# A change to a kernel

A Trainium2 kernel in Tile. Each change is traced through the code before it is run; then its result is given, and at the end why.

## The inputs

From the reference program:

~~~python
D_MODEL = 1024
BATCH = 1
SEQ = 1024
DEPTH = 1
NSA_HEADS = 8
NSA_KV_GROUPS = 2
NSA_HEAD_DIM = 64
CMP_BLOCK = 32
CMP_STRIDE = 16
CMP_HIDDEN = 128
SEL_BLOCK = 64
SEL_TOPK = 8
WINDOW = 512
Q_BLOCK = 128
GLA_HEADS = 4
GLA_DK = 64
GLA_DV = 128
GLA_CHUNK = 64
GLA_LOWRANK = 16
GLA_TAU = 16.0
D_FF = 2816
EPS = 1e-6
NEG_INF = -1e30
FORCE = 1e9
NSA_Q_W = NSA_HEADS * NSA_HEAD_DIM
NSA_KV_W = NSA_KV_GROUPS * NSA_HEAD_DIM
GLA_K_W = GLA_HEADS * GLA_DK
GLA_V_W = GLA_HEADS * GLA_DV
D_MIX = NSA_Q_W + GLA_V_W
IN_SPLITS = (NSA_Q_W, NSA_KV_W, NSA_KV_W, NSA_KV_W, NSA_KV_W, NSA_KV_W, NSA_KV_W, NSA_HEADS * 3, GLA_K_W, GLA_K_W, GLA_V_W, GLA_V_W, GLA_LOWRANK)
D_IN_PROJ = sum(IN_SPLITS)
kernel_name = 'nsa_gla_macaron_hybrid'
_drawn_inputs = setup_inputs
def setup_inputs(seed: int = 0) -> dict:
    key = jax.random.key(seed)
    ks = jax.random.split(key, 24)
    f32 = jnp.float32
    def nrm(k, shape, scale):
        return jax.random.normal(k, shape, f32) * scale
    def gain(k, n):
        return 1.0 + 0.02 * jax.random.normal(k, (DEPTH, n), f32)
    L = DEPTH
    return {
        'x': nrm(ks[0], (BATCH, SEQ, D_MODEL), 1.0),
        'ffn1_norm': gain(ks[1], D_MODEL),
        'ffn1_w_gate': nrm(ks[2], (L, D_MODEL, D_FF), D_MODEL ** -0.5),
        'ffn1_w_up': nrm(ks[3], (L, D_MODEL, D_FF), D_MODEL ** -0.5),
        'ffn1_w_down': nrm(ks[4], (L, D_FF, D_MODEL), D_FF ** -0.5),
        'mix_norm': gain(ks[5], D_MODEL),
        'w_in': nrm(ks[6], (L, D_MODEL, D_IN_PROJ), D_MODEL ** -0.5),
        'nsa_pe_k': nrm(ks[7], (L, CMP_BLOCK, NSA_HEAD_DIM), 0.02),
        'nsa_w1_k': nrm(ks[8], (L, CMP_BLOCK * NSA_HEAD_DIM, CMP_HIDDEN), (CMP_BLOCK * NSA_HEAD_DIM) ** -0.5),
        'nsa_w2_k': nrm(ks[9], (L, CMP_HIDDEN, NSA_HEAD_DIM), CMP_HIDDEN ** -0.5),
        'nsa_pe_v': nrm(ks[10], (L, CMP_BLOCK, NSA_HEAD_DIM), 0.02),
        'nsa_w1_v': nrm(ks[11], (L, CMP_BLOCK * NSA_HEAD_DIM, CMP_HIDDEN), (CMP_BLOCK * NSA_HEAD_DIM) ** -0.5),
        'nsa_w2_v': nrm(ks[12], (L, CMP_HIDDEN, NSA_HEAD_DIM), CMP_HIDDEN ** -0.5),
        'gla_w_a2': nrm(ks[13], (L, GLA_LOWRANK, GLA_K_W), GLA_LOWRANK ** -0.5),
        'gla_b_a': nrm(ks[14], (L, GLA_K_W), 0.1),
        'gla_norm': gain(ks[15], GLA_DV),
        'w_out': nrm(ks[16], (L, D_MIX, D_MODEL), D_MIX ** -0.5),
        'ffn2_norm': gain(ks[17], D_MODEL),
        'ffn2_w_gate': nrm(ks[18], (L, D_MODEL, D_FF), D_MODEL ** -0.5),
        'ffn2_w_up': nrm(ks[19], (L, D_MODEL, D_FF), D_MODEL ** -0.5),
        'ffn2_w_down': nrm(ks[20], (L, D_FF, D_MODEL), D_FF ** -0.5),
        'final_norm': 1.0 + 0.02 * jax.random.normal(ks[21], (D_MODEL,), f32),
    }
def setup_inputs(seed=0):
    import zlib
    import numpy as np
    out = dict(_drawn_inputs(seed))
    spreads = {}
    factors = {'ffn1_norm': 5.148,
     'mix_norm': 3.223,
     'nsa_pe_k': 200.0,
     'nsa_pe_v': 200.0,
     'gla_b_a': 3.404,
     'gla_norm': 21.069,
     'ffn2_norm': 29.276,
     'final_norm': 20.714}
    for name, (base, spread) in spreads.items():
        noise = np.random.default_rng([zlib.crc32(name.encode()), seed]).standard_normal(out[name].shape)
        drawn = base * np.exp(spread * noise) if base else spread * noise
        out[name] = __import__('jax').numpy.asarray(drawn.astype(out[name].dtype))
    for name, factor in factors.items():
        out[name] = (out[name] * factor).astype(out[name].dtype)
    return out
~~~

## The kernel

This version passes the check below. Parts that the changes do not touch are left out, as marked.

~~~python
from contextlib import ExitStack
import concourse.bass as bass
import concourse.tile as tile
from concourse import mybir
F32 = mybir.dt.float32
R32 = mybir.dt.float32r
BF = mybir.dt.bfloat16
I32 = mybir.dt.int32
AF = mybir.ActivationFunctionType
OP = mybir.AluOpType
AX = mybir.AxisListType
PSUM = bass.MemoryType.PSUM
D = 1024
T = 1024
KT = 8
# ... lines 16 to 30 left out
class Layer:
    def __init__(self, ctx, tc, ins, out, dbg):
# ... lines 33 to 49 left out
        self.nbank = self.reserve = 0
# ... lines 51 to 70 left out
    def weight(self, i):
# ... lines 72 to 74 left out
        if any(w is self.wtile[i] for w, _ in self.wrest):
# ... lines 76 to 116 left out
    def pairs(self, j):
        if self.ring[j] is None:
# ... lines 119 to 124 left out
    def unring(self):
        for j, e in enumerate(self.ring):
# ... lines 127 to 136 left out
        return (self.ps if i < 4 else self.pp[1]).tile([128, 512], F32, name="bank", tag=f"b{i}")
    def bank(self):
        self.nbank += 1
        return self.one_bank(self.nbank % 3)
    def split(self, hi, lo, src):
        self.nc.scalar.activation(hi, src, AF.Copy)
        self.nc.vector.tensor_tensor(lo, src, hi.bitcast(F32), OP.subtract)
    def mm3(self, ps, w, x, first, last):
        mm = self.nc.tensor.matmul
        mm(ps, w[0], x[0], start=first, stop=False, skip_group_check=True)
        mm(ps, w[0], x[1], start=False, stop=False, skip_group_check=True)
        mm(ps, w[1], x[0], start=False, stop=last, skip_group_check=True)
# ... lines 149 to 156 left out
    def fetch(self, n=1):
        for _ in range(n):
# ... lines 159 to 161 left out
            if self.ring[self.away.get(i, i % 6)] is None and self.room(self.ringkind) < 2:
# ... lines 163 to 172 left out
    def settle(self):
        for w, raw in self.wrest:
            for j in range(2):
                self.nc.vector.tensor_tensor(w[j][:, 1], raw[:, j * 512:j * 512 + 512], w[j][:, 0].bitcast(F32), OP.subtract)
        self.wrest = []
    def squares(self, st, x, ts, k, eng, first="acc"):
# ... lines 179 to 182 left out
        elif n == 1 and first == "acc":
            sq = self.nt.tile([128, 512], F32, name="acc", bufs=1)
        else:
            sq = self.nt.tile([128, 512], F32, name=first if n == 1 else "sq")
# ... lines 187 to 197 left out
    def rms(self, st, bank=3):
        nc = self.nc
        sums = st["sums"]
        nt = sums[0].shape[1] // 128
        ss = (self.one_bank(bank) if isinstance(bank, int) else bank[0])[:, :nt]
        for i, sq in enumerate(sums):
            for tt in range(nt):
                nc.tensor.matmul(ss[:, tt:tt + 1], sq[:, tt * 128:tt * 128 + 128], self.ones, start=(i == 0 and tt == 0),
                                 stop=(i == len(sums) - 1 and tt == nt - 1), skip_group_check=True)
# ... lines 207 to 214 left out
        for tt in range(nt):
            nc.tensor.matmul(st["rb"][:, tt * 128:tt * 128 + 128], r[:, tt:tt + 1].to_broadcast([128, 128]),
                             self.ident, start=(tt == 0), stop=(tt == nt - 1), skip_group_check=True)
        yield
    def norm(self, st, x, h, which, half, bank=3, inplace=False, wait=0, pace=1):
# ... lines 220 to 226 left out
    def normed(self, rb, x, h, which, half, inplace=False, pace=1):
# ... lines 228 to 240 left out
    def halve(self, t, src):
        self.nc.scalar.activation(t[:, 0], src, AF.Copy)
        return lambda: self.nc.vector.tensor_tensor(t[:, 1], src, t[:, 0].bitcast(F32), OP.subtract)
    def lift(self, x, h, which, half, k):
# ... lines 245 to 247 left out
        nc.scalar.activation(hi, xk, AF.Copy, scale=gain)
        nc.vector.scalar_tensor_tensor(h[half][k][:, 1], xk, gain, hi.bitcast(F32), op0=OP.mult, op1=OP.subtract)
    def combine(self, x, B, std, pace=1):
        nc = self.nc
        lo, hi = slice(0, 512), slice(512, T)
        minus = lambda o, p, q: nc.vector.tensor_tensor(o, p, q, OP.subtract)
# ... lines 254 to 287 left out
    def ffn(self, w, B, rb, std, late, load, raws, hooks):
        nc = self.nc
        S, V, G, W, X, Y, Z, Q, L = [], {}, [], {}, {}, {}, {}, {}, {}
# ... lines 291 to 294 left out
        minus = lambda o, p, q: nc.vector.tensor_tensor(o, p, q, OP.subtract)
# ... lines 296 to 299 left out
        def sums(f, what):
# ... lines 301 to 305 left out
            for o, p, q, op in ((s1, a21, a22, OP.add), (s2, s1, a11, OP.subtract), (s3, a11, a21, OP.subtract)) \
                    if what else ((s4, a12, s2, OP.subtract),):
# ... lines 308 to 313 left out
        def ready(f, q, kinds):
# ... lines 315 to 321 left out
            def low():
                nc.vector.tensor_tensor(t[:, 1], a, t[:, 0].bitcast(F32), OP.subtract)
# ... lines 324 to 334 left out
        def product(f, q, b, bank, first, last, post=None, keep=False):
            def mm():
# ... lines 337 to 341 left out
                for k in range(4):
                    ks = slice(k * 128, k * 128 + 128)
                    self.mm3(ps, (wt[:, 0, ks], wt[:, 1, ks]), (bt[k][:, 0], bt[k][:, 1]), first and k == 0,
# ... lines 345 to 378 left out
        def plain(f, half):
            def gate():
                z, u = Q.pop((f, half))
                scale = None if half else rb()
                t0 = L[f][:, 0] if half else extra()[1][:, f % 2]
                t = self.nt.tile([128, 512], F32, name="acc", bufs=1) if half else t0
                if scale is not None:
                    z, u, p = *[self.nt.tile([128, 512], F32, name=n) for n in ("hf", "sq")], (z, u)
                    nc.vector.tensor_tensor(z, p[0], scale, OP.mult)
                nc.scalar.activation(t, z, AF.Tanh, scale=0.5)
                if scale is not None:
                    nc.vector.tensor_tensor(u, p[1], scale, OP.mult)
# ... lines 391 to 411 left out
        def strassen(f):
            def pair():
                if f not in X:
                    X[f], Y[f] = [self.one_bank((f - FT) % 2 * 2 + i) for i in range(2)]
                    partner(f)
                return X[f]
# ... lines 418 to 421 left out
            def p1():
                st["a"] = self.nt.tile([128, 512], F32, name="hf")
                snap(st["a"], X[f])
            def p2():
# ... lines 426 to 428 left out
                nc.scalar.activation(t, a, AF.Tanh, scale=0.5)
                todo.append([0, lambda: nc.vector.scalar_tensor_tensor(t, t, 1.0, a, op0=OP.add, op1=OP.mult)])
            def p6():
                snap(extra()[0][:, 0], X[f])
            def p5():
                snap(G[0][:, 1], X[f])
                todo.append([0, lambda: nc.vector.tensor_tensor(G[0][:, 1], Y[f], G[0][:, 1], OP.add)])
            def p3():
                z = X.pop(f)
                t = st["t1"] = self.nt.tile([128, 512], F32, name="acc", bufs=1)
                nc.scalar.activation(t, z, AF.Tanh, scale=0.5)
# ... lines 440 to 449 left out
            return {1: lambda: product(f, "A11", "11", pair, True, True, p1),
                    2: lambda: product(f, "A12", "21", z, True, True, p2),
# ... lines 452 to 458 left out
        row = lambda f, i: w[f, 2, :, i * 512:i * 512 + 512]
# ... lines 460 to 464 left out
        for j, p in enumerate(zip(twos(("w", 6), lambda k: row(HK + k, 1)), opnd(6), opnd(7))):
            r = [(("R", k), [w[k, 2]]) for k in range(2 * j, min(2 * j + 2, HK))]
            loads += [r[0], *p, *r[1:]]
        for j, p in enumerate(zip(twos(("w", 3), lambda k: row(HK + k, 0)), opnd(5), opnd(4))):
# ... lines 469 to 473 left out
        def stream(room, n=99):
            while loads and n and self.room("TA") > room and (len(have) < AHEAD2 or not room):
                key, srcs = loads.pop(0)
                t = have[key] = self.take("TA", "in", F32)
                for i, src in enumerate(srcs):
# ... lines 479 to 533 left out
        def second(q, k):
            one = q in (1, 6, 5, 3)
            half, og = {1: (0, 0), 2: (0, 0), 6: (0, 1), 7: (1, 1), 5: (1, 1), 4: (0, 1), 3: (1, 0)}[q]
            ts = slice(half * 512, half * 512 + 512)
            def mm(js, ks, cs=slice(0, 512)):
                if one not in banks:
                    banks[one] = [self.one_bank(i) for i in ((0, 1, 6, 7) if one else (2, 3, 4, 5))]
                for j in js:
                    for k in ks:
                        a, b, o = a2[q, k], b2[q, k], slice(j * 128, j * 128 + 128)
                        self.mm3(banks[one][j][:, cs], (a[:, 0, o], a[:, 1, o]), (b[:, 0, cs], b[:, 1, cs]),
# ... lines 545 to 549 left out
            def store(j, cs=slice(0, 512)):
                ot, tc = og * 4 + j, slice(ts.start + cs.start, ts.start + cs.stop)
                nc.vector.scalar_tensor_tensor(x_[0][:, ot, tc], banks[one][j][:, cs], 0.25, x_[0][:, ot, tc],
# ... lines 553 to 566 left out
            if k == HK - 1:
                for cs in hooks.get("parts", (slice(0, 512),)):
                    for j in range(4):
                        seq.append((("3", j), None, lambda j=j, cs=cs: mm((j,), last, cs),
                                    lambda j=j, cs=cs: store(j, cs)))
                seq.append((("3", 4), None, lambda: done(last), None))
        for half in range(2):
# ... lines 574 to 609 left out
        def step(i=None):
            n = at_[0]
            key, make = seq[n][:2]
            if make and key not in made:
                kinds = "TAR" if n < turn else "TA"
                if key[0] == "2":
                    if (i is None or n > i) and self.room("TA") < (6 if key[1] == 5 else 5):
                        return False
                    stream(7 if n >= turn else 4)
                elif i is not None and n > i and self.room(kinds) < 2 + self.reserve:
# ... lines 620 to 629 left out
        def go():
            for i, (key, _, mm, post) in enumerate(seq):
# ... lines 632 to 655 left out
    def fm(self, i, cols, h, half, often=2):
# ... lines 657 to 664 left out
    def tm(self, p, ws, n, h, i, ks=range(KT), first=True, last=True):
        half, ts = i // 4, slice(i % 4 * 128, i % 4 * 128 + 128)
        per = 1024 // n
        mm = self.nc.tensor.matmul
        for k in ks:
            c = k % per * n
            w = self.weight(ws + k // per)[c // 512]
            c = slice(c % 512, c % 512 + n)
            a, b = h[half][k][:, 0, ts], h[half][k][:, 1, ts]
            f, l = first and k == 0, last and k == KT - 1
            mm(p, a, w[:, 0, c], start=f, stop=False, skip_group_check=True)
            mm(p, a, w[:, 1, c], start=False, stop=False, skip_group_check=True)
            mm(p, b, w[:, 0, c], start=False, stop=l, skip_group_check=True)
            if k % 2:
                self.tick()
    def gates_and_decays(self, gsT, gT, gates, la, wa, w3):
        nc = self.nc
        nc.scalar.activation(w3, wa, AF.Copy)
        nc.vector.tensor_tensor(w3[64:], wa[64:], w3[64:].bitcast(F32), OP.subtract)
        pg = self.pair()[:, 0, :256].rearrange("p (i c) -> p i c", i=8)
        for i in range(8):
            nc.tensor.transpose(pg[:, i], gT[:, i * 128:i * 128 + 128], self.ident[:32, :32])
        nc.scalar.activation(gates, pg, AF.Tanh, scale=0.5)
        nc.vector.tensor_scalar(gates, gates, 0.5, 0.5, op0=OP.mult, op1=OP.add)
        yield
        zs = []
        for j in range(4):
            if j % 2 == 0:
                pair = self.pair()
            z = pair[:, j % 2].rearrange("p (i c) -> p i c", i=2)
            for i in range(2):
                c = (2 * j + i) * 128
                nc.tensor.matmul(z[:, i], gsT[:96, c:c + 128], w3, start=(i == 0), stop=(i == 1),
                                 skip_group_check=True)
            nc.scalar.activation(la[:, 2 * j:2 * j + 2], z, AF.Abs)
            zs.append(z)
            yield
        nc.scalar.activation(la, la, AF.Exp, scale=-1.0)
        yield
        nc.scalar.activation(la, la, AF.Ln, bias=1.0)
        yield
        for j, z in enumerate(zs):
            lj = la[:, 2 * j:2 * j + 2]
            nc.vector.scalar_tensor_tensor(lj, z, 0.0, lj, op0=OP.min, op1=OP.subtract)
        yield
    def gla(self, h, qk, la, gv, wr, og_dram, one, work):
        nc, tc, ins = self.nc, self.tc, self.ins
        cg = one.tile([128, 256], F32, name="cg")
        nc.gpsimd.dma_start(cg, ins["c_gla"])
        gn = one.tile([128, 128], F32, name="gn")
        nc.gpsimd.dma_start(gn, ins["gla_norm"].to_broadcast([128, 128]))
        triu, amask = cg[:, :128], cg[:, 128:].bitcast(I32)
        S = [one.tile([128, 2, 256], F32, name=f"S{i}") for i in range(2)]
        A_sb = [one.tile([128, 2, 2, 128], F32, name=f"A{i}") for i in range(2)]
        qz = [one.tile([128, 2, 128], F32, name=f"qz{i}") for i in range(2)]
        for t in S[:1] + A_sb:
            nc.vector.memset(t, 0.0)
        rows = [slice(j * 64, j * 64 + 64) for j in range(2)]
# ... lines 723 to 747 stand in the diff
            ts = slice(i * 128, i * 128 + 128)
            nc.gpsimd.tensor_tensor(qz[i % 2], qk[:, 0:2, ts], D[i]["eb"], OP.mult)
        def scores(i, p):
            A = p[:, :, 256:].rearrange("p j (r t) -> p j r t", r=2)
# ... lines 752 to 758 stand in the diff
        def scores2(i, A, kp):
            am = A_sb[i % 2]
            nc.vector.copy_predicated(am, amask[:, None, None, :].to_broadcast([128, 2, 2, 128]), A)
            kt = work.tile([128, 2, 128], F32, name="kt")
            nc.scalar.activation(kt, kp, AF.Copy)
            D[i].update(am=am, kt=kt)
        def update(kt, v):
            kv = self.pair().rearrange("p c (a v) -> p c a v", a=2)
            for pr in range(2):
                for c, cs in enumerate(rows):
# ... lines 769 to 774 stand in the diff
                for pr in range(2):
                    for j, s in enumerate(rows):
                        nc.tensor.matmul(o[j][cs, pr], qz[i % 2][s, pr, cs], S[c][s, pr, j * 128:j * 128 + 128],
                                         start=False, stop=(c == 1 and pr == 1), skip_group_check=True)
            if i < 7 or c == 0:
                for pr in range(2):
                    nc.vector.scalar_tensor_tensor(S[1 - c][:, pr], S[c][:, pr],
                                                   eb[:, pr, c * 64 + 63:c * 64 + 64], kv[:, c, pr],
                                                   op0=OP.mult, op1=OP.add)
        def finish(i, o, sg):
            og = self.nt.tile([128, 512], F32, name="acc", bufs=1).rearrange("p (h t) -> p h t", h=4)
            for j in range(2):
                nc.scalar.activation(og.rearrange("p (r j) t -> p j r t", j=2)[:, j], o[j], AF.Square)
            ss = work.tile([128, 4], F32, name="ss")
            nc.vector.tensor_reduce(ss, og, AX.X, OP.add)
            nc.vector.tensor_scalar(ss, ss, 4.0 / 128, 4.0 * EPS, op0=OP.mult, op1=OP.add)
            nc.gpsimd.tensor_tensor(ss, ss, self.mhalf, OP.pow)
            og = self.nt.tile([128, 512], F32, name="sq").rearrange("p (h t) -> p h t", h=4)
            for hd in range(4):
                nc.vector.scalar_tensor_tensor(og[:, hd], o[hd % 2][:, hd // 2], ss[:, hd:hd + 1], sg[:, hd],
                                               op0=OP.mult, op1=OP.mult)
            return og
        def out(i, og, parts):
            n = 4 // len(parts)
            ot = work.tile([128, 2, 512], R32, name="ot", bufs=1)
            for hd in range(4):
                nc.tensor.transpose(parts[hd // n][:, hd % n], og[:, hd], self.ident)
            for k, pT in enumerate(parts):
                o = ot[:, :, k * n * 128:(k + 1) * n * 128].rearrange("p s (r t) -> p s r t", r=n)
                self.split(o[:, 0], o[:, 1], pT)
            half, ts = i // 4, slice(i % 4 * 128, i % 4 * 128 + 128)
            for s in range(2):
                nc.sync.dma_start(og_dram[half][:, s, 4:8, ts],
                                  ot[:, s].bitcast(F32).rearrange("p (h t) -> p h t", h=4))
        def lead():
            for i in range(2):
                b = decay(i)
                decay2(i, b)
                yield
                decay3(i)
                yield
                yield
            p = self.pair()
            sc = scores(0, p)
            scores2(0, *sc)
            yield
        D, og = {}, None
        self.side.append(lead())
# ... lines 823 to 829 stand in the diff
                p = D[i + 2]["p"]
            elif i < 7:
                p = self.pair()
            if i < 7:
                sc = scores(i + 1, p)
            if b is not None:
                decay2(i + 2, b)
            if sc:
                scores2(i + 1, *sc)
            eb, am = D[i]["eb"], D[i]["am"]
# ... lines 840 to 850 stand in the diff
            nc.vector.scalar_tensor_tensor(sg, sg, 1.0, p4, op0=OP.add, op1=OP.mult)
            inter(i, 1, o, eb, kv)
            if i < 6:
                decay3(i + 2)
            nc.gpsimd.tensor_tensor(sg, sg, gn[:, None, :].to_broadcast([128, 4, 128]), OP.mult)
            if og is not None:
                out(i - 1, og, [t[:, 2:] for t in o4])
            og = finish(i, o, sg)
        self.later(4)
        yield
        out(7, og, [self.one_bank(3).rearrange("p (h t) -> p h t", h=4)])
    def compress(self, X, Kc, Vc, one):
        nc, tc, ins = self.nc, self.tc, self.ins
        for t in (Vc, Kc):
            nc.vector.memset(t.bitcast(F32), 0.0)
        W = []
        for b in range(2):
            W.append([one.tile([128, 16, 128], F32, name="w1"), one.tile([128, 64], F32, name="w2"),
                      one.tile([128, 16], F32, name="pe")])
            for t, n in zip(W[b], ("w1", "w2", "pe")):
                nc.scalar.dma_start(t, ins[n][b])
        yield
        def product(b):
            w1, _, pe = W[b]
            m = one.tile([128, 16, 128], F32, name="m", bufs=1)
            nc.gpsimd.tensor_tensor(m, w1, pe[:, :, None].to_broadcast([128, 16, 128]), OP.mult)
            return m
        m = product(0)
        yield
        for b, (w1, w2, pe) in enumerate(W):
            p = self.one_bank(3)
            pz = p[:, :126].rearrange("p (g n) -> p g n", g=2)
            pb = one.tile([128, 128], F32, name="pb", bufs=1)
            nc.vector.tensor_reduce(pb, m.rearrange("p j h -> p h j"), AX.X, OP.add)
# ... lines 885 to 891 stand in the diff
            nc.tensor.matmul(p[:, 128:129], pb, self.ones, start=False, stop=True, skip_group_check=True)
            z = one.tile([128, 126], F32, name="z")
            nc.vector.tensor_copy(z, p[:, :126])
            nc.vector.tensor_scalar(z, z, p[:, 128:129], None, op0=OP.add)
            u = one.tile([128, 126], F32, name="u")
            nc.vector.tensor_tensor(u, z, z, OP.mult)
            nc.vector.tensor_scalar(u, u, 0.044715, 1.0, op0=OP.mult, op1=OP.add)
            nc.vector.tensor_tensor(u, u, z, OP.mult)
            nc.scalar.activation(u, u, AF.Tanh, scale=0.7978845608028654)
            yield
            nc.vector.scalar_tensor_tensor(u, u, 1.0, z, op0=OP.add, op1=OP.mult)
            c = one.tile([64, 128], F32, name="c", bufs=1)
            p2 = p[:, 256:]
            yield
            if b == 0:
                nc.tensor.matmul(p2[:64, :126], w2, u, start=True, stop=True)
                for g in range(2):
                    nc.scalar.activation(Kc[g * 64:g * 64 + 64, g, :63], p2[:64, g * 63:g * 63 + 63], AF.Copy,
                                         scale=0.5)
            else:
                for g in range(2):
                    nc.tensor.matmul(p2[:63, g * 64:g * 64 + 64], u[:, g * 63:g * 63 + 63], w2,
                                     start=True, stop=True)
                nc.scalar.activation(c[:63], p2[:63, :128], AF.Copy, scale=0.5)
                for g in range(2):
                    cg = c[:63, g * 64:g * 64 + 64]
                    hi = one.tile([64, 64], R32, name="hi")
                    nc.scalar.activation(hi[:63], cg, AF.Copy)
                    for s in (slice(0, 63), slice(64, 127)):
                        nc.vector.tensor_copy(Vc[s, g, :64], hi[:63].bitcast(F32))
                        nc.vector.tensor_tensor(Vc[s, g, 64:], cg, hi[:63].bitcast(F32), OP.subtract)
    def queries(self, w, q0, h, Qfd, Q1d, K2, masks, st, early, start):
        nc, tc, ins = self.nc, self.tc, self.ins
        cm, idb, cs = masks
        nc.gpsimd.dma_start(cm, ins["c_mask"])
        nc.gpsimd.dma_start(idb, ins["c_ident"])
        nc.sync.dma_start(cs, ins["c_sel"])
        for b in range(2):
            for g in range(2):
                nc.gpsimd.dma_start(K2[b, g][64:], ins["c_kx"][b])
        for r, half in [(0, 0), (0, 1)] + [(r, half) for half in HF for r in (1, 2, 3)]:
            p = self.fm(w + r, 128, h, half, 2 if half == HF[0] else 1) if r else q0[half]
            q = early() if (r, half ^ HF[0]) in EQ else st.tile([128, 4, 2, 128], R32, name="q")
            qf = self.nt.tile([128, 512], F32, name="hf")
            nc.scalar.activation(qf, p, AF.Copy, scale=0.125)
            self.split(q[:, :, 0], q[:, :, 1], qf.rearrange("p (b t) -> p b t", b=4))
# ... lines 938 to 945 left out
    def keys(self, w, h, K1, K2, V):
        nc = self.nc
        for b in range(2):
            for half in range(2):
                ts = slice(half * 512, half * 512 + 512)
                p = self.fm(w + 4 + b, 128, h, half, 1)
                for g in range(2):
# ... lines 953 to 956 left out
                    nc.vector.tensor_tensor(K2[b, g][:64, ts], pg, hi, OP.subtract)
            self.later(1)
        for j in range(4):
            p = self.bank().rearrange("p (i v d) -> p i v d", i=2, v=4)
            for i in range(2):
                self.tm(p[:, i], w + 6, 256, h, 2 * j + i, first=(i == 0), last=(i == 1))
            for i in range(2):
                nc.scalar.activation(V[:, 2 * j + i, :, :64], p[:, i], AF.Copy)
                nc.vector.tensor_tensor(V[:, 2 * j + i, :, 64:], p[:, i],
                                        V[:, 2 * j + i, :, :64].bitcast(F32), OP.subtract)
    def compressed(self, b, Q, masks, scr, small, bank, out, pcd, seld):
        nc = self.nc
        cm, idb, cs = masks
        many = lambda t: t[:, :, None].to_broadcast([128, 8, 64])
# ... lines 971 to 974 left out
        nc.tensor.matmul(s, self.ident_r, Q[:, 1].bitcast(R32), start=True, stop=False,
                         skip_group_check=True)
        for r in range(4):
            nc.tensor.matmul(s[:, 2 * r:2 * r + 2], Q[:, 0, r * 128:r * 128 + 128], self.Kc, start=False, stop=(r == 3),
                             skip_group_check=True)
# ... lines 980 to 984 left out
        nc.vector.tensor_reduce(nm, s, AX.X, OP.max)
        nc.vector.tensor_tensor(p, s, many(nm), OP.subtract)
        yield
        yield
        nc.scalar.activation(p, p, AF.Exp)
        yield
        yield
        nc.vector.tensor_reduce(den, p, AX.X, OP.add)
        nc.vector.reciprocal(den, den)
        if b == 0:
            nc.vector.tensor_scalar(den, den, cs[:, 128:129], None, op0=OP.mult)
# ... lines 996 to 1001 left out
        if b >= 4:
            t = scr[:, 512:768].rearrange("p (r g n) -> p r g n", r=2, g=2)
            pr = p.rearrange("p (r g) n -> p r g n", g=2)
            nc.gpsimd.tensor_tensor(t, pr[:, :2], pr[:, 2:], OP.add)
# ... lines 1006 to 1010 left out
            keep = cs[:, 0:64].rearrange("p (b s) -> p b s", b=4)
            add = cs[:, 64:128].rearrange("p (b s) -> p b s", b=4)
            im = word(32, 32).rearrange("p (g s) -> p g s", g=2)
            nc.vector.tensor_reduce(im, ip, AX.X, OP.add)
            nc.vector.tensor_tensor(im[:, :, 1:], im[:, :, 1:], ip[:, :, :15, 3], OP.add)
            nc.vector.tensor_tensor(im, im, keep[:, b - 4, None, :].to_broadcast([128, 2, 16]), OP.mult)
            nc.vector.tensor_tensor(im, im, add[:, b - 4, None, :].to_broadcast([128, 2, 16]), OP.add)
# ... lines 1018 to 1024 left out
        if b >= 4:
            tri = cm[:, 256:512].rearrange("p (j i) -> p j i", i=16)[:, None].to_broadcast([128, 2, 16, 16])
            rk = word(64, 32).rearrange("p (g s) -> p g s", g=2)
            c1, c2 = [scr[:, o:o + 256].bitcast(BF).rearrange("p (g j i) -> p g j i", g=2, j=16) for o in (512, 768)]
            vi = im[:, :, None, :].to_broadcast([128, 2, 16, 16])
            vj = im[:, :, :, None].to_broadcast([128, 2, 16, 16])
# ... lines 1031 to 1036 left out
            nc.vector.tensor_reduce(rk, c1, AX.X, OP.add)
# ... lines 1038 to 1046 left out
        nc.gpsimd.tensor_tensor(pt[:, 1], f, pt[:, 0].bitcast(F32), OP.subtract)
# ... lines 1048 to 1075 left out
    def attention(self, queries, Q, pcd, K1, K2, V, og_dram, h0, masks):
        nc, tc, ins, gates, Vc = self.nc, self.tc, self.ins, self.gates, self.Vc
        with ExitStack() as ctx:
            pp = ctx.enter_context(tc.tile_pool(name="pp", bufs=PB))
            tp = ctx.enter_context(tc.tile_pool(name="tp", bufs=5))
            one = ctx.enter_context(tc.tile_pool(name="one", bufs=1))
            sp = ctx.enter_context(tc.tile_pool(name="sp", bufs=2))
            cm, idb, cs = masks
            md, mw = cm[:, :128], cm[:, 128:256]
            cnt = [0, 0]
            def soft(b, br, rs, g, Q):
# ... lines 1087 to 1095 left out
                for i, r in enumerate(rs):
                    for c in range(nch):
                        k0 = lo * 128 + c * w
                        for j, kk in enumerate((K1, K2)):
                            nc.tensor.matmul(s[:, i + c, :w], Q[:, j, r], kk[br, g][:, k0:k0 + w],
                                             start=(j == 0 and i % per == 0), stop=False, skip_group_check=True)
# ... lines 1102 to 1104 left out
                    for m0, m in masks:
                        c = i + m0 // w
                        o0 = m0 % w
                        nc.tensor.matmul(s[:, c, o0:o0 + 128], idb, m, start=False, stop=(i % per == per - 1),
                                         skip_group_check=True)
# ... lines 1110 to 1117 left out
                def top():
                    if nr == 1:
                        nc.vector.tensor_reduce(nm[:, :1], sv, AX.XY, OP.max, negate=True)
                    else:
                        nc.vector.tensor_reduce(nm[:, :nr], sv, AX.X, OP.max, negate=True)
                def exp():
                    for i in range(nr):
                        nc.scalar.activation(p[:, i].rearrange("p (c w) -> p c w", c=nch), sv[:, i * nch:i * nch + nch],
                                             AF.Exp, bias=nm[:, i:i + 1], accum_out=den[:, i:i + 1])
                def scale():
                    rd = sp.tile([128, 4], F32, name="rd", bufs=4)
                    nc.vector.reciprocal(rd[:, :nr], den[:, :nr])
                    for i, r in enumerate(rs):
                        hd = g * 4 + r
                        gt = gates[:, b, hd * 3 + 1 + br:hd * 3 + 2 + br]
                        eng = nc.vector if b < SD or b < SE and i == 0 else nc.gpsimd
                        eng.tensor_scalar(p[:, i], p[:, i], rd[:, i:i + 1], gt, op0=OP.mult, op1=OP.mult)
                return dict(p=[p[:, i] for i in range(nr)], lo=lo, nk=n // 128, top=top, exp=exp, scale=scale)
# ... lines 1136 to 1142 left out
            def tiles(b, br, g, P, st):
                lo, nk = P[0]["lo"], P[0]["nk"]
                heads = [p for u in P for p in u["p"]]
                def step(k):
# ... lines 1147 to 1158 left out
                    nc.vector.tensor_tensor(pt[:, 1], t, pt[:, 0].bitcast(F32), OP.subtract)
                    def product():
                        if br and k == 0:
                            st["o", g] = self.one_bank(2)
                            mm(st["o", g], Vc[:, g], st["pc"][:, g], start=True, stop=False, skip_group_check=True)
                        o, v = st["o", g], V[:, lo + k, 2 * br + g]
                        last = not br and k == nk - 1
                        mm(o, v, pt[:, 0], start=False, stop=False, skip_group_check=True)
                        mm(o, v, pt[:, 1], start=False, stop=last, skip_group_check=True)
# ... lines 1168 to 1173 left out
            def collect(b, g, o):
# ... lines 1175 to 1191 left out
                nc.gpsimd.tensor_tensor(lo.bitcast(R32), lo, hi, OP.subtract)
                half, ts = b // 4, slice(b % 4 * 128, b % 4 * 128 + 128)
                eng = nc.gpsimd if (b, g) == ORDER[-1] else nc.sync
                for s, t in enumerate((hi, lo)):
# ... lines 1196 to 1201 left out
            def step_ends():
                for _ in range(2 * len(ends) - 1):
                    if ends and next(ends[0][0], ends) is ends:
# ... lines 1205 to 1225 left out
            work, done, prev, P = [], [], None, {}
            nxt = scores(0)
            for n, (b, g, br, rs) in enumerate(units):
# ... lines 1229 to 1231 left out
                if done and done[0][0] > (LA if b < QUAD else LB if b < 4 else LC if b == 4 else LD):
                    work += done.pop(0)[1]
                    quota, owed = max(len(work) * len(rs) / 4, QM), 0.5
                take = []
                if work:
                    owed += quota
                    take = [work.pop(0) for _ in range(min(int(owed), len(work)))]
                    owed -= len(take)
                cur["top"]()
                if prev:
                    prev["scale"]()
# ... lines 1243 to 1246 left out
                    next(t)
                nxt = scores(n + 1)
                flush(2)
                for t in take[2:]:
                    for _ in range(3):
                        next(t)
                flush(2)
                prev = cur
                step_ends()
                P.setdefault((b, g, br), []).append(cur)
                if rs[-1] == 3:
                    done.append([0, tiles(b, br, g, P[b, g, br], res[b])])
                if (b, g, br, rs[0]) == (*ORDER[-2], 1, 0):
                    self.weights(self.wproj)
                    self.owed = 0
                    self.raws(0)
                if n == len(units) - WF:
                    self.fetch()
                elif n > len(units) - WF:
                    self.settle()
                first_half()
            prev["scale"]()
            for _, d in done:
                work += d
            for t in work:
                for _ in t:
                    pass
                flush(2)
                step_ends()
                first_half()
            flush()
        return step_ends, ends
    def mixer(self, x, h, w, free_x, new_x):
        nc, tc, ins = self.nc, self.tc, self.ins
        xs = self.xs
        Qfd = self.dram.tile([8, 128, 4, 128], F32, name="Qfd")
        Q1d = self.dram.tile([8, 2, 128, 4, 128], F32, name="Q1d")
        og = [self.dram.tile([128, 2, KT, 512], F32, name=f"og{i}") for i in range(2)]
        c0 = ExitStack()
        with ExitStack() as c2:
            gp = c2.enter_context(tc.tile_pool(name="gp", bufs=1))
            la = gp.tile([128, 8, 256], F32, name="la")
            qk = gp.tile([128, 4, T], F32, name="qk")
            with ExitStack() as c1:
                one = c1.enter_context(tc.tile_pool(name="one", bufs=1))
                gsT = one.tile([96, T], R32, name="gsT")
# ... lines 1293 to 1299 stand in the diff
                        for o in (0, 64):
                            nc.scalar.activation(gsT[o:o + 32, ts], p[:32], AF.Identity, bias=unit[:32])
                        nc.scalar.activation(gT[:, ts], p[32:64], AF.Copy)
                        nc.vector.scalar_tensor_tensor(gsT[32:64, ts], p[:32], unit[:32], gsT[:32, ts].bitcast(F32),
                                                       op0=OP.add, op1=OP.subtract)
# ... lines 1305 to 1316 stand in the diff
                    for i in range(3 if half else 6):
                        ev(i, half, self.fm(w + i, 64 if i == 0 else 128, h, half))
                        if half:
                            self.later(1)
                free_x()
                mc = c0.enter_context(tc.tile_pool(name="mc", bufs=1, side="right"))
                gates = self.gates = mc.tile([128, 8, 32], F32, name="gates")
                Kc = self.Kc = mc.tile([128, 2, 64], F32, name="Kc")
                Vc = self.Vc = mc.tile([128, 2, 128], R32, name="Vc")
                cp = c1.enter_context(tc.tile_pool(name="cp", bufs=2))
                wa = cp.tile([96, 256], F32, name="wa", bufs=1)
                for o in (0, 32, 64):
                    nc.gpsimd.dma_start(wa[o:o + 32], ins["w_a2"])
                w3 = cp.tile([96, 256], R32, name="w3", bufs=1)
                comp = self.compress(X, Kc, Vc, cp)
                next(comp)
                next(comp)
                self.side.append(self.braid([(0, self.gates_and_decays(gsT, gT, gates, la, wa, w3)), (1, comp)], 4, 0))
                for i, half in ((3, 1), (4, 1), (5, 1), (6, 0), (6, 1)):
                    ev(i, half, self.fm(w + i, 128, h, half))
                    if half:
                        self.later(1)
                self.drain()
            gq = c2.enter_context(tc.tile_pool(name="gq", bufs=1))
            work = c2.enter_context(tc.tile_pool(name="work", bufs=2))
            gv = gq.tile([128, 8, 512], F32, name="gv")
            gla = self.gla(h, qk, la, gv, w + 11, og, gq, work)
            next(gla)
            for i in range(8):
                p = self.one_bank(i % 2)
                self.tm(p, w + 7, 512, h, i)
                nc.scalar.activation(gv[:, i], p, AF.Copy)
            self.later(4)
# ... lines 1350 to 1357 stand in the diff
        with ExitStack() as c3:
            kp = c3.enter_context(tc.tile_pool(name="kp", bufs=1, side="right"))
            K1 = {(b, g): kp.tile([128, T], R32, name=f"K1{b}{g}") for b in range(2) for g in range(2)}
            K2 = {(b, g): kp.tile([128, T], R32, name=f"K2{b}{g}") for b in range(2) for g in range(2)}
            vp = c3.enter_context(tc.tile_pool(name="vp", bufs=1, side="right"))
            V = vp.tile([128, 8, 4, 128], R32, name="V")
            cm = vp.tile([128, 512], BF, name="cm")
            idb = vp.tile([128, 128], BF, name="idb")
            cs = vp.tile([128, 4 * 32 + 1], F32, name="cs")
            masks = cm, idb, cs
            self.ident_r = vp.tile([128, 128], R32, name="ident_r")
            nc.gpsimd.dma_start(self.ident_r, ins["c_ident"])
            qp = c3.enter_context(tc.tile_pool(name="qp", bufs=4, side="right"))
            qtile = lambda dt: qp.tile([128, 4, 2, 128], dt, name="q", tag="q")
            def plain(n):
                t = qtile(F32).rearrange("p r g t -> p (r g t)").rearrange("p (s n) -> p s n", s=2)
                return t
            def queries(b, g):
                t = qtile(R32).rearrange("p r s t -> p (r s t)").rearrange("p (s r t) -> p s r t", s=2, r=4)
                f = t.bitcast(F32)
                gs = slice(g * 64, g * 64 + 64)
                for ps, j, s in ((slice(0, 64), 0, 0), (slice(64, 128), 0, 1), (slice(0, 64), 1, 0)):
                    nc.sync.dma_start(f[ps, j], Q1d[b, s, gs])
                if b < 4:
                    nc.sync.dma_start(f[64:, 1], self.qx[b, :, g].bitcast(F32))
                else:
                    nc.sync.dma_start(f[64:96, 1], self.qx[b, :32, g].bitcast(F32))
                    nc.sync.dma_start(f[112:, 1], self.qx[b, 48:, g].bitcast(F32))
                    nc.sync.dma_start(f[96:112, 1], seld[b - 4, :, None, g].to_broadcast([16, 4, 128]))
                return t
            pcd = self.dram.tile([8, 128, 2, 512], F32, name="pcd")
            seld = self.dram.tile([4, 16, 2, 128], F32, name="seld")
            Qf, Q, room, there, due = {}, {}, [], [], []
            def load(n):
                if EARLY[n] // 4 in there:
                    Qf[n] = plain(n)
                    nc.sync.dma_start(Qf[n][:, 0], Qfd[EARLY[n]].rearrange("p r t -> p (r t)"))
                    nc.sync.dma_start(Qf[n][:, 1], self.bias[EARLY[n]].bitcast(F32))
                else:
                    due.append(n)
            def start(half):
                there.append(half)
                if half == HF[0]:
                    for n in range(PRE):
                        load(n)
                    self.side.append(self.braid([(SLOT[n], chain(n, SLOT[n])) for n in range(8)], APART, DELAY))
# ... lines 1404 to 1428 left out
            with tc.tile_pool(name="st", bufs=1, side="right") as st:
# ... lines 1430 to 1461 left out
    def run(self, ffn=True):
        nc, tc, ins = self.nc, self.tc, self.ins
        st = [None]
# ... lines 1465 to 1477 left out
        def one(w, f, m, cut=None):
            t = self.take("RTA", "up", F32, (128, 1024)) if m else self.raw.tile([128, 1024], F32, name="raw", tag="raw")
            raws.setdefault(f, [None, None])[m] = t
            for cs in cut or (slice(0, 1024),):
                nc.sync.dma_start(t[:, cs], w[f, m][:, cs])
                if cut and cs.start == 0:
                    load_x(0, 1, 1)
        def loader(w):
            def load(f):
                for m in range(2):
                    one(w, f, m)
# ... lines 1489 to 1493 left out
        def load_x(half, k, n=2):
            nc.sync.dma_start(x[:, k:k + n, half * 512:half * 512 + 512],
                              ins["xT"][:, k:k + n, half * 512:half * 512 + 512])
        w1, w2 = ins["w_f1"], ins["w_f2"]
        load_x(0, 0, 1)
        one(w1, 0, 0, (slice(0, 512), slice(512, 1024)))
        load_x(0, 2)
        load_x(0, 4)
        one(w1, 0, 1)
        load_x(0, 6)
        for m in range(2):
            one(w1, 1, m)
# ... lines 1506 to 1518 left out
        def first(std):
# ... lines 1520 to 1524 left out
            rms = [self.rms(n, 6 + i) for i, n in enumerate(ns)]
            rb = rms_of[0] = self.take("TA", "rb", F32)
            for half, t0 in enumerate((0, 24)):
# ... lines 1528 to 1571 left out
        def post(ts, ot):
            half, xx = ts.start // 512, xb[0]
            if acc[0] is None:
# ... lines 1575 to 1601 left out
        step, settle, go = self.ffn(w1, B, lambda: rms_of[0][:, 0], std, 5, loader(w1), raws,
# ... lines 1603 to 1606 left out
        self.side.append(first(std))
        go()
        self.later(4)
        while hm[1] is None:
# ... lines 1611 to 1620 left out
        def second(x):
            for half in range(2):
                if half:
                    while hg[1] is None:
# ... lines 1625 to 1642 left out
        def post2(ts, ot):
            half = ts.start // 512
            if acc[0] is None:
# ... lines 1646 to 1657 left out
        for half in range(2):
# ... lines 1659 to 1690 left out
def pack(inputs):
# ... lines 1692 to 1703 left out
    at = dict(q=0, kc=512, vc=640, ks=768, vs=896, kw=1024, vw=1152, gn=1280, gq=1304, gk=1560, gv=1816,
# ... lines 1705 to 1708 left out
    rows = lambda c: list(c.reshape(c.shape[1] // 128, 1024 // c.shape[1], 128, c.shape[1])
                          .transpose(0, 2, 1, 3).reshape(-1, 128, 1024))
    tiles = [feat(np.concatenate([col("ga", 0, 16), zero(16), col("gn", 0, 24), zero(72)], 1))]
    tiles += [feat(col(n)) for n in ("kc", "vc")]
    tiles += [feat(col(n, o)) for n in ("gq", "gk") for o in (0, 128)]
    tiles += rows(col("gv", 0, 512)) + rows(col("gr", 0, 512))
    tiles += [feat(np.concatenate([col("q", i * 64, 64), col("q", 256 + i * 64, 64)], 1)) for i in range(4)]
    tiles += [feat(col(n)) for n in ("ks", "kw")]
    tiles += rows(np.concatenate([col("vs"), col("vw")], 1))
# ... lines 1718 to 1723 left out
    both = lambda n: np.stack([a[f"nsa_{n}_k"][0], a[f"nsa_{n}_v"][0]])
    r["w1"] = both("w1").reshape(2, 16, 128, 128).transpose(0, 2, 1, 3)
# ... lines 1726 to 1738 left out
    same = (i[:, None] <= i[None]) & (i[:, None] // 64 == i[None] // 64)
# ... lines 1740 to 1770 left out
def kernel(**inputs):
# ... lines 1772 to 1776 left out
    for name, a in pack(inputs).items():
        arrays[f"in_{name}_dram"] = a
        ins[name] = nc.dram_tensor(f"in_{name}_dram", a.shape, mybir.dt.from_np(a.dtype),
# ... lines 1780 to 1786 left out
~~~

## The check

Each version is built for the chip and then run in the instruction-level simulator with its race detector on. The run must end, and the outputs must be finite and agree with the reference within bounds. A version can fail by a data race, a semaphore race, a deadlock, NaN or inf, wrong values, a read of memory that it has not written, or a refusal by the build. The simulator fills memory that was never written with NaN and refuses most reads of bytes that still belong to an earlier tile. Tile gives a tile its slot at its first write; tiles of one tag take their slots in the order in which the code first writes them, while other ready work may be reordered; a deadlock over slots is found when the kernel is built. The race detector takes semaphore waits and drains, with what follows from them, as order. Queue order serves between TensorE's matmuls and transposes, except in the row-tile case below; on another engine it does not order a compute instruction's write after an earlier compute instruction's read, whatever the distance. It also counts as data races, when nothing orders them, two engines on one PSUM bank and 32-partition quadrant, reads included; two matmuls from different row tiles of one tiling mode into one bank and quadrant; and two Pool instructions in which different Q7 cores both read or both write the same 16 partitions, the cores being counted from each operand's start partition. A wait on an engine's compute instruction covers its earlier compute instructions. Most reads of SBUF or PSUM bytes last written under another tensor's name are refused, padding included.

## Change 1, to the kernel above

~~~diff
--- before.py
+++ after.py
@@ -723,25 +723,26 @@
         def decay(i):
             ts = slice(i * 128, i * 128 + 128)
             st = D[i] = {"p": self.pair()}
-            b = st["p"][:, 0, :256].rearrange("p (a t) -> p a t", a=2)
+            b = st["p"][:, :, :128].rearrange("p c (a t) -> p c a t", a=2)
             for pr in range(2):
-                nc.tensor.matmul(b[:, pr], la[:, i, pr * 128:pr * 128 + 128], triu,
-                                 start=(pr == 0), stop=(pr == 1), skip_group_check=True)
-            return b
+                for c, cs in enumerate(rows):
+                    nc.tensor.matmul(b[:, c, pr], la[cs, i, pr * 128:pr * 128 + 128], triu[cs, cs],
+                                     start=(pr == 0), stop=(pr == 1), skip_group_check=True)
+            return b.rearrange("p c a t -> p a c t")
         def decay2(i, b):
             ts = slice(i * 128, i * 128 + 128)
             eb = work.tile([128, 2, 128], F32, name="eb", bufs=3)
-            nc.scalar.activation(eb, b, AF.Exp)
+            split = lambda t: t.rearrange("p a (c t) -> p a c t", c=2)
+            nc.scalar.activation(split(eb), b, AF.Exp)
             ki = work.tile([128, 2, 128], F32, name="ki")
-            nc.scalar.activation(ki, b, AF.Exp, scale=-1.0)
-            bl = work.tile([128, 4, 1], F32, name="bl")
-            b4 = b.rearrange("p a (c t) -> p (a c) t", c=2)
-            nc.vector.tensor_copy(bl, b4[:, :, 63:64])
-            es = work.tile([128, 4, 64], F32, name="es")
-            nc.vector.tensor_tensor(es, bl.to_broadcast([128, 4, 64]), b4, OP.subtract)
+            nc.scalar.activation(split(ki), b, AF.Exp, scale=-1.0)
+            bl = work.tile([128, 2, 2, 1], F32, name="bl")
+            nc.vector.tensor_copy(bl, b[:, :, :, 63:64])
+            es = work.tile([128, 2, 2, 64], F32, name="es")
+            nc.vector.tensor_tensor(es, bl.to_broadcast([128, 2, 2, 64]), b, OP.subtract)
             nc.scalar.activation(es, es, AF.Exp)
             nc.vector.tensor_tensor(ki, qk[:, 2:4, ts], ki, OP.mult)
-            kst = es.rearrange("p (a c) t -> p a (c t)", c=2)
+            kst = es.rearrange("p a c t -> p a (c t)")
             nc.vector.tensor_tensor(kst, qk[:, 2:4, ts], kst, OP.mult)
             D[i].update(eb=eb, ki=ki, kst=kst)
         def decay3(i):
@@ -752,7 +753,7 @@
             for pr in range(2):
                 for j, s in enumerate(rows):
                     nc.tensor.matmul(A[:, j, pr], D[i]["ki"][s, pr], qz[i % 2][s, pr], start=True, stop=True)
-            kp = p[:, 1, :256].rearrange("p (a t) -> p a t", a=2)
+            kp = p[:, :, 128:256]
             for pr in range(2):
                 nc.tensor.transpose(kp[:, pr], D[i]["kst"][:, pr], self.ident)
             return A, kp
@@ -769,6 +770,14 @@
                     nc.tensor.matmul(kv[:, c, pr], kt[cs, pr], v[cs, pr * 256:pr * 256 + 256],
                                      start=True, stop=True)
             return kv
+        def intra(i, o, am):
+            for pr in range(2):
+                for first in rows:
+                    for j in range(2):
+                        s = rows[j] if first is rows[0] else rows[1 - j]
+                        hd = 2 * pr + j
+                        nc.tensor.matmul(o[j][s, pr], am[s, j, pr, s], gv[s, i, hd * 128:hd * 128 + 128],
+                                         start=(pr == 0), stop=False, skip_group_check=True)
         def inter(i, c, o, eb, kv):
             cs = slice(c * 64, c * 64 + 64)
             if i or c:
@@ -823,7 +832,8 @@
         yield
         for i in range(8):
             pr = self.one_bank(i % 2 * 2)
-            self.tm(pr, wr, 512, h, i, range(0, 4))
+            cut = 4 if i < 7 else 6
+            self.tm(pr, wr, 512, h, i, range(0, cut))
             p = b = sc = None
             if i < 6:
                 b = decay(i + 2)
@@ -840,11 +850,9 @@
             kv = update(D[i]["kt"], gv[:, i])
             o4 = [self.one_bank(1 + 2 * j).rearrange("p (h t) -> p h t", h=4) for j in range(2)]
             o = [t[:, :2] for t in o4]
-            for hd in range(4):
-                nc.tensor.matmul(o[hd % 2][:, hd // 2], am[:, hd % 2, hd // 2], gv[:, i, hd * 128:hd * 128 + 128],
-                                 start=(hd < 2), stop=False, skip_group_check=True)
+            intra(i, o, am)
             inter(i, 0, o, eb, kv)
-            self.tm(pr, wr, 512, h, i, range(4, 8))
+            self.tm(pr, wr, 512, h, i, range(cut, 8))
             sg = work.tile([128, 4, 128], F32, name="sg", bufs=1)
             p4 = pr.rearrange("p (h t) -> p h t", h=4)
             nc.scalar.activation(sg, p4, AF.Tanh, scale=0.5)
@@ -885,7 +893,7 @@
             if b == 0:
                 m = product(1)
             for j in range(16):
-                nc.tensor.matmul(pz, w1[:, j], X[b][:, :, j:j + 8 * 62 + 1:8], start=(j == 0), stop=False,
+                nc.tensor.matmul(pz, w1[:, j], X[b][:, :, j % 8, j // 8:j // 8 + 63], start=(j == 0), stop=False,
                                  skip_group_check=True)
                 if j % 8 == 7:
                     yield
@@ -1293,7 +1301,7 @@
                 gT = one.tile([32, T], F32, name="gT")
                 unit = one.tile([64, 1], F32, name="unit")
                 nc.gpsimd.dma_start(unit, ins["c_unit"])
-                X = [one.tile([128, 2, 512], F32, name=f"X{b}") for b in range(2)]
+                X = [one.tile([128, 2, 8, 64], F32, name=f"X{b}") for b in range(2)]
                 def ev(i, half, p):
                     ts = slice(half * 512, half * 512 + 512)
                     if i == 0:
@@ -1305,12 +1313,12 @@
                     elif i > 2:
                         nc.scalar.activation(qk[:, i - 3, ts], p, AF.Copy, scale=0.125 if i < 5 else 1.0)
                     else:
-                        p2 = p.rearrange("p (t e) -> p t e", e=2)
+                        p2 = p.rearrange("p (n j e) -> p n j e", j=8, e=2)
                         for g in range(2):
                             for e in range(2):
                                 f = nc.vector.tensor_copy if e else nc.scalar.copy
-                                f(X[i - 1][e * 64:e * 64 + 64, g, half * 256:half * 256 + 256],
-                                  p2[g * 64:g * 64 + 64, :, e])
+                                f(X[i - 1][e * 64:e * 64 + 64, g, :, half * 32:half * 32 + 32]
+                                  .rearrange("p j n -> p n j"), p2[g * 64:g * 64 + 64, :, :, e])
                 for half in range(2):
                     if half:
                         self.drain()
@@ -1350,8 +1358,8 @@
             self.drain()
             next(gla)
             q0 = []
+            self.nbank = 2
             for half in range(2):
-                self.nbank = 2 * half + 1
                 q0.append(self.fm(w + 15, 128, h, half))
             for _ in gla:
                 pass
~~~

### Trace

1. The hunks in order, without judgement.
   - `decay`: the cumulative-sum product becomes four matmuls of 64 rows. Their outputs lie in columns 0:128 of both banks of the pair.
   - `decay2`: the views of `b`, `bl` and `es` become 4-D. Tags `eb`, `ki`, `bl` and `es` stay.
   - `scores`: `kp` moves from bank 1, columns 0:256, to columns 128:256 of both banks.
   - `intra`: new. It makes eight matmuls of 64×64 weights into `o[j]`, banks 1 and 3.
   - Main loop: `cut` is 4, or 6 for i=7; `intra` replaces four full 128-row matmuls.
   - `compress`, `X` and `ev`: `X` becomes [128,2,8,64].
   - `q0`: `self.nbank = 2` is set once, before the loop.

2. Does `decay` compute the same values?
   - `la[cs, i, ...]` and `triu[cs, cs]` both start at partition 0 or 64, with K=64, M=128, N=64. The operands match.
   - The off-diagonal blocks of `triu` are dropped. The fill of `c_gla` is left out apart from the `same` line, which requires `i // 64` to be equal on both sides. The per-chunk use `eb[:, pr, c*64+63]` also fits a block-diagonal sum. So the dropped part is zero as far as the print shows.

3. Do the `decay` row tiles collide?
   - Chunk c has row tile 64c and writes `b[:, c, pr]`, which is bank c. Row tile 0 meets bank 0 only, and row tile 64 meets bank 1 only.
   - `start=(pr == 0)` clears bank c, and pr=1 writes other columns whose bits are clear, so it overwrites.
   - `scores` writes `A[:, j, pr]` from row tile 64j into bank j, the same pairing. `update` does likewise with `kv[:, c, pr]`. No crossing arises here.

4. Do the regions of the shared pair stay apart?
   - In iteration 0, `decay(2)` fills 0:128 of both banks, and `scores(1, p)` uses 256:512 for A and 128:256 for `kp`. They are disjoint.
   - A later `start=True` in the bank clears bits, not data, and the sums in `b` are already complete.
   - ACT and DVE reads of `b` now touch both banks, and Tile serializes two engines on one bank of a tensor.
   - `kp[:, pr]` is still [128,128], and `kt` copies [128,2,128].

5. `decay2` shapes: `b` is [128,2,2,64] (a, c, t), and `split(eb)` has the same shape. `bl` takes t=63, and `es` flattens to [128,2,128]. Each DVE instruction has one PSUM input: `es` reads SBUF `bl` and PSUM `b`.

6. `intra`, run for pr=0:
   - first=rows[0]: j=0, s=0:64, row tile 0 into bank 1, partitions 0:64; then j=1, s=64:128, row tile 64 into bank 3, partitions 64:128.
   - first=rows[1]: j=0, s=64:128, row tile 64 into bank 1, partitions 64:128; then j=1, s=0:64, row tile 0 into bank 3, partitions 0:64.
   - Within `intra` each bank × quadrant sees one row tile only. Each pr=0 `start` clears only its own two quadrants, so pr=1 is sound numerically. The omitted cross-chunk blocks of `am` are zero where the mask matches `same`.

7. What follows on TensorE in the same banks? `inter(i, 0, ...)` comes directly after, and for i≥1 issues `nc.tensor.matmul(o[j][cs, pr], qz[i % 2][s, pr, cs], S[c][s, pr, ...])` with `s = rows[j]`. The row tile is 64j; the output quadrants follow `cs`.
   - c=0, j=0: row tile 0 into bank 1, partitions 0:64. `intra` used row tile 0 there.
   - c=0, j=1: row tile 64 into bank 3, partitions 0:64. `intra` wrote that region from row tile 0.
   - c=1, j=0: row tile 0 into bank 1, partitions 64:128. `intra` wrote that from row tile 64.
   - Both groups have K=64 and M=64, hence one 64×64 tiling mode. The removed code had K=128 and M=128, a different mode with a single row tile.

8. Does anything order the two?
   - For i=1, c=0, j=1 the inputs are `qz[1]`, from Pool in `lead()`'s `decay3(1)`, and `S[0]`, written by DVE in `inter(0, 1)` from `kv` of iteration 0. Both producers depend on PE work older than `intra(1)`, so waiting on them says nothing of `intra(1)`.
   - No other engine reads `o` between the two calls. The first reads are in `finish`.
   - Tile adds no help: the Trainium skill's PSUM page says different row tiles may not access one bank at the same time and that software must synchronize them. The language's queue-order rule between TensorE instructions excludes row tiles.
   - So `intra`'s last matmul (pr=1, j=1, row tile 0, bank 3, partitions 0:64) is followed closely by row tile 64 into the same bank and quadrants, with no wait between.

9. Can `self.tm` between `inter(i, 0)` and `inter(i, 1)` help? It may separate the c=1 pair, but not the c=0 pair of step 8, which occurs for i=1 to 7.

10. The remaining places.
   - `compress`: old index j+8n is now row j%8, column j//8+n, at most 1+62=63 of 64. `ev` writes position 8n+j into [j, n] with n from half*32. Both halves together fill all 64 columns before the reads.
   - `tm` with `cut`=6: k=0..5, then 6..7; `first` and `last` still fall at k=0 and k=7.
   - `nbank`=2 gives banks 0 and 1 for `q0`, if `fm` takes one bank each; its body is left out.

11. Weighing: numerics and shapes appear sound. The fault is the unordered pair of row tiles in banks 1 and 3, between `intra` and `inter`. It is a PSUM conflict present on the written schedule from iteration 1, possibly from iteration 0 through c=1. The forecast is a data race.

Verdict before the run: it fails with a data race (chance of passing: 9 in 100).

### Result

The version failed with a data race.

~~~text
PsumBankConflict: PSUM bank conflict (core 0): PE WRITE(bank_6429) and the earlier PE WRITE(bank_6429) both use PSUM bank 1, partitions 64-95, and nothing orders them: the earlier instruction is PE instruction #3480 and engine PE is only synchronized with PE instructions through #3473. PSUM collision: two Tensor Engine matmuls from different row tiles (stationary operands at SBUF partitions 64 and 0, tiling mode 64x64) write the same PSUM bank quadrant (partitions 64-127 and 64-127) without ordering. The PE array runs different row tiles of one tiling mode concurrently; on trn2 this is NRT error 1004 (PSUM_COLLISION) at 4 or more fp32 columns per matmul and silently wrong sums at 1-2 columns.
Prior Instruction I-6437 :  PE Matmult out=[dt.float32@bank_6429_set+32896:[[512, 64], [1, 128]]] in=[dt.float32@gv_6098_set+262400:[[4096, 64], [1, 128]], dt.float32@A0_6105_set+32960:[[512, 64], [1, 64]]] start_tensor_calc=False stop_tensor_calc=False tile_size=(64, 64) tile_position=(64, 64) 
Current Instruction I-6472 :  PE Matmult out=[dt.float32@bank_6429_set+32768:[[512, 64], [1, 128]]] in=[dt.float32@S1_6104_set:[[512, 64], [1, 128]], dt.float32@qz0_6107_set+64:[[256, 64], [1, 64]]] start_tensor_calc=False stop_tensor_calc=False tile_size=(64, 64) tile_position=(0, 64) 
~~~

## Trying a fix

Step 7 found it: its c=1, j=0 case is the message's pair, A0/gv at row tile 64 against S1/qz0 at row tile 0, bank 1, already in iteration 0. The crossed blocks need another tiling mode, as the removed 128-row products had; the two uncrossed blocks can keep 64 rows.

~~~diff
--- before.py
+++ after.py
@@ -777,5 +777,6 @@
                         s = rows[j] if first is rows[0] else rows[1 - j]
                         hd = 2 * pr + j
-                        nc.tensor.matmul(o[j][s, pr], am[s, j, pr, s], gv[s, i, hd * 128:hd * 128 + 128],
+                        k = s if first is rows[0] else slice(0, 128)
+                        nc.tensor.matmul(o[j][s, pr], am[k, j, pr, s], gv[k, i, hd * 128:hd * 128 + 128],
                                          start=(pr == 0), stop=False, skip_group_check=True)
         def inter(i, c, o, eb, kv):
~~~

Bank 1 partitions 64:128 and bank 3 partitions 0:64 now get 128-row, 64-column products, a different tiling mode from `inter`; the other quadrants see row tile 64j from both functions. The added rows of `am` are its zero blocks, as in the passing kernel. The new risk is the 128x64 shape with output at partition 64, and a second fault hidden in the later hunks. Neither looks likely. Chance of passing: 84 in 100.

The patched version passed the check.

The pass confirms that the mismatched row tiles were the fault; the patched version was not run on a chip. The patch cures it and adds no wait. It gives up the 64-row form for the two crossed blocks per `pr`, four of the eight matmuls. The forecast's "its zero blocks" rests on the left-out fill of `c_gla`, though the kernel before the change multiplied those rows too. The printed code shows no other place to mend.

## Why change 1 failed

The deciding rule, in the message and the Trainium skill's PSUM page, is that different row tiles of one tiling mode must not access one bank and quadrant at once, and queue order does not separate them. Before the change the 128-row products used another mode, so of the matmuls that write `o` only those of `inter` used 64-row tiles, tile 0 in bank 1 and tile 64 in bank 3.

A chip would probably be harmed too, though none was run: from i=1, `inter(i, 0)` reaches bank 3 almost directly after `intra`, at 128 columns. The reported pair has twelve `tm` matmuls between in code order, so it alone might not overlap.

The trace in hindsight. Steps 7 and 8 decided it, and both hold: `inter` fixes the row tile by j, while half of `intra` used the other one.

Step 9 is wrong about order in "It may separate the c=1 pair": the `tm` calls can put time between the two, but they bring no wait that covers `intra`, and the message reports that very pair unordered at i=0. Step 5's "Each DVE instruction has one PSUM input" should read at most one: the two products with `qk` read SBUF only.

Step 8's c=0 pair at i=1 was not reached by the failing run. Steps 2 and 6 rest on the left-out fill of `c_gla`, step 10 partly on the body of `fm`. The patched version keeps the split `decay`, the moved `kp`, the new `X` layout, `cut` and `nbank`, so the doubts of steps 2 and 10 are settled for this check. So is that of step 6: the uncrossed products still omit the cross-chunk blocks of `am`, both kinds between them, and one `amask` serves both j.

To carry over. When a full 128-row matmul is split into 64-row pieces, list for every matmul into the same accumulator its row tile, tiling mode, bank and quadrants, including untouched neighbours; where two row tiles of one mode meet in one bank and quadrant, look for a semaphore wait or an explicit drain, since queue order does not serve.
